# A change to a kernel

A Trainium2 kernel in raw Bass. Each change is traced through the code before it is run; then its result is given, and at the end why.

## The inputs

From the reference program:

~~~python
D_MODEL = 1024
BATCH = 1
SEQ = 1024
DEPTH = 1
DEC_BATCH = 8
DEC_SEQ = 8
PAST_LEN = 8192
PAGE_SIZE = 128
D_LRU = D_MODEL // 2
LRU_HEADS = 8
LRU_HD = D_LRU // LRU_HEADS
LRU_CONV = 4
LRU_C = 8.0
D_SC = D_MODEL // 4
SC_CONV = 3
MEM_HEADS = 4
MEM_HD = (D_MODEL // 4) // MEM_HEADS
D_MEM = MEM_HEADS * MEM_HD
N_MEM = 256
D_MIX = D_LRU + D_SC + D_MEM
D_IN = 2 * D_LRU + 3 * D_SC + D_MEM
PEER_HEADS = 8
N_KEYS = 128
N_EXPERTS = N_KEYS * N_KEYS
PEER_DK = 256
PEER_TOPK = 16
PEER_BLOCK = 128
LN_EPS = 1e-5
RMS_EPS = 1e-6
DEEPNORM_ALPHA = (2.0 * DEPTH) ** 0.25
DEEPNORM_BETA = (8.0 * DEPTH) ** -0.25
kernel_name = 'hymba_rglru_shortconv_peer_step'
~~~

The reference program's inputs, by name, type and shape:

~~~text
x_prompt: float32 [1, 1024, 1024]
x_sample: float32 [8, 8, 1024]
mem_prompt: float32 [1, 256, 1024]
cache_mem_k: float32 [1, 8, 256, 4, 64]
cache_mem_v: float32 [1, 8, 256, 4, 64]
state_lru_conv: float32 [1, 8, 3, 512]
state_lru_h: float32 [1, 8, 512]
state_sc_conv: float32 [1, 8, 2, 256]
w_in: float32 [1, 1024, 2048]
lru_conv_w: float32 [1, 4, 512]
lru_conv_b: float32 [1, 512]
w_rg_a: float32 [1, 8, 64, 64]
b_rg_a: float32 [1, 512]
w_rg_x: float32 [1, 8, 64, 64]
b_rg_x: float32 [1, 512]
lru_lambda: float32 [1, 512]
sc_conv_w: float32 [1, 3, 256]
w_mem_kv: float32 [1, 1024, 512]
g_lru: float32 [1, 512]
g_sc: float32 [1, 256]
g_mem: float32 [1, 256]
w_out: float32 [1, 1024, 1024]
ln1_g: float32 [1, 1024]
ln1_b: float32 [1, 1024]
peer_wq: float32 [1, 1024, 2048]
peer_keys: float32 [1, 8, 2, 128, 128]
peer_u: float32 [1, 16384, 1024]
peer_v: float32 [1, 16384, 1024]
ln2_g: float32 [1, 1024]
ln2_b: float32 [1, 1024]
~~~

## The kernel

This version passes the check below. Parts that the changes do not touch are left out, as marked.

~~~python
import numpy as np
import concourse.bass as bass
from concourse import mybir
F32 = mybir.dt.float32
U32 = mybir.dt.uint32
ALU = mybir.AluOpType
ACT = mybir.ActivationFunctionType
AX = mybir.AxisListType
P = 128
D = 1024
KD = D // P
SEQ, SB, SS = 1024, 8, 8
NS = SB * SS
NT = SEQ + NS
NTD = NT + NS
BLOCKS = [(0, 384), (384, 384), (768, 320)]
LASTP = SEQ - 768
D_LRU, D_SC, D_MEM = 512, 256, 256
CL, CS, CM = D_LRU // P, D_SC // P, D_MEM // P
HD, MH, NM = 64, 4, 256
MC = NM // P
LRU_CONV, SC_CONV = 4, 3
PH, DK, NK, TOPK = 8, 128, 128, 16
SIDES = 2 * PH
SLOTS = PH * TOPK
TILES = SEQ // P
RING = 8
SETS = 4
COLS = 8
HALF = D // 2
WIN = 3
ALPHA = 2.0 ** 0.25
LN_EPS, RMS_EPS = 1e-5, 1e-6
LRU_C = 8.0
LOW = -3.0e38
PARAMS = [("conv_w", LRU_CONV * CL), ("conv_b", CL), ("b_a", CL), ("b_x", CL), ("lam", CL),
          ("sc_w", SC_CONV * CS), ("g", CL + CS + CM), ("h0", CL * SB)]
PCOL, NPAR = {}, 0
for _n, _w in PARAMS:
    PCOL[_n] = NPAR
    NPAR += _w
STATES = [("conv_p", CL * 3), ("h_p", CL), ("sc_p", CS * 2), ("conv_s", CL * SB * 3), ("h_s", CL * SB),
          ("sc_s", CS * SB * 2)]
SCOL, NST = {}, 0
for _n, _w in STATES:
    SCOL[_n] = NST
    NST += _w
PASSES = [(0, [0]), (0, [1]), (0, [2, 3])] + [(t, [0, 1, 2, 3]) for t in range(1, TILES)] + [(TILES, [0, 1])]
GROUPS_OF = [(t, c, m, ks) for t, ks in PASSES for m in range(8) for c in range(4)]
SLOT = [(t, c, m, k, g, i) for g, (t, c, m, ks) in enumerate(GROUPS_OF) for i, k in enumerate(ks)]
NSLOT = len(SLOT)
TILE_END = [max(n for n in range(NSLOT) if SLOT[n][0] == t) + 1 for t in range(TILES + 1)]
UNIT = [(t, k) for t in range(TILES + 1) for k in range(4 if t < TILES else 2)]
NUNIT = len(UNIT)
def window(u):
    t, k = UNIT[u]
    if t == 0:
        return (None, (0, 32), (32, 16), (48, 16))[k]
    if t == 1:
        return 64 + 16 * k, 16
    return 128 * (t - 1) + 32 * k, 32
AT = {window(u)[0]: u for u in range(1, NUNIT)}
class Carver:
    def __init__(self, arena, at):
        self.arena, self.at = arena, at
    def take(self, cols):
        a = self.arena[:, self.at:self.at + cols]
        self.at += cols
        return a
class Chain:
    def __init__(self, eng, sem):
        self.eng, self.sem, self.n = eng, sem, 0
    def did(self, ins):
        ins.then_inc(self.sem, 1)
        self.n += 1
        return self.n
    def wait(self):
        self.eng.wait_ge(self.sem, self.n)
    def link(self, ins):
        self.did(ins)
        self.wait()
    def restart(self):
        self.eng.sem_clear(self.sem)
        self.n = 0
def build(nc, A, O):
    ctx = []
    def sem(name):
        s = nc.semaphore(name)
        ctx.append(s)
        return s.__enter__()
    def sb(name, shape, dt=F32):
        t = nc.sbuf_tensor(name, shape, dt)
        ctx.append(t)
        return t.__enter__()
    ARENA = 50560
    arena_t = sb("arena", [P, ARENA])
    arena = arena_t[:, :]
    w = Carver(arena, 0)
# ... lines 99 to 146 left out
    n = Carver(arena, c.at)
    xt, x1o, x1To = [None, None], [None, None], [None, None]
    xt[1], x1o[1], x1To[1], xt[0], x1o[0], x1To[0] = (n.take(D) for _ in range(6))
    rep0 = c.take(D)
    sel = c.take(8 * P + 8 * 32)
    sel_s = sel[:, 0:8 * P].rearrange("p (m q) -> p m q", m=8)
    masks = sel[:, 8 * P:].rearrange("p (m q) -> p m q", m=8)
    c.at = n.at - 3 * D
    xrep = [rep0, c.take(D)]
    x1b = [x1b0, c.take(D)]
    x1Tn = c.take(D).rearrange("p (k t) -> p k t", k=KD)
    assert max(x.at for x in (r, b, c, n)) <= ARENA, [x.at for x in (r, b, c, n)]
    consts = sb("consts", [P, 2 * P + TOPK])
    ident, ones = (consts[:, i * P:(i + 1) * P] for i in range(2))
    iota16 = consts[:, 2 * P:2 * P + TOPK]
    par = sb("par", [P, NPAR])
    hb = sb("hb", [P, 8 * CL])
    st = sb("st", [P, NST])
    scst = sb("scst", [P, CS * SB * 2])
    cvst = sb("cvst", [P, CL * SB * 3])
    small = sb("small", [P, 64])
    eps = sb("eps", [P, 2])
    bst = sb("bst", [P, 12])
    mv = sb("mv", [P, 4])
    mvr = sb("mvr", [P, 4])
    bsr = sb("bsr", [P, 12])
    val = sb("val", [P, 4 * TOPK])
    idx = sb("idx", [P, 4 * TOPK], U32)
    idxf = sb("idxf", [P, 4 * TOPK])
    top = sb("top", [P, 2 * TOPK])
    ci = sb("ci", [P, 2 * TOPK], U32)
    ch = sb("ch", [P, 4 * TOPK], U32)
    ef = sb("ef", [P, 4 * TOPK])
    eg = sb("eg", [P, 2 * 2 * TOPK])
    den = sb("den", [P, 4])
    idxT = [sb(f"idxT{i}", [P, 4 * 32], U32) for i in range(2)]
    gT = [sb(f"gT{i}", [P, 4 * 32]) for i in range(2)]
    acts = sb("acts", [P, COLS])
    gel = sb("gel", [P, COLS])
    wt = sb("wt", [P, COLS])
    wset = [sb(f"wset{i}", [P, 32]) for i in range(SETS)]
    pt = nc.psum_tensor("ps", [P, 8 * 512], F32)
    ctx.append(pt)
    ps = pt.__enter__()
    bank = [ps[:, i * 512:(i + 1) * 512] for i in range(8)]
    ld = {k: sem("ld_" + k) for k in ("consts", "par", "cvst", "scst", "wrg", "memT", "wkv", "ln", "ckT", "cv",
                                      "wout", "wq", "keys", "x1T0", "x1T", "sel")}
    ld_x1b = [sem(f"ld_x1b{i}") for i in range(2)]
    ld_xT = [sem(f"ld_xT{i}") for i in range(3)]
    ld_win = [sem(f"ld_win{i}") for i in range(WIN)]
    ld_xt = [sem(f"ld_xt{i}") for i in range(2)]
    st_kv, st_state, st_y = sem("st_kv"), sem("st_state"), sem("st_y")
    st_x1 = [sem(f"st_x1_{i}") for i in range(2)]
    st_x1T = [sem(f"st_x1T_{i}") for i in range(2)]
    proj_done, evac_done = sem("proj_done"), sem("evac_done")
    kv_done, kv_copied, kt_done, kt_copied = sem("kv_done"), sem("kv_copied"), sem("kt_done"), sem("kt_copied")
    conv_done, gate_mm, gate_ev, tau_done = sem("conv_done"), sem("gate_mm"), sem("gate_ev"), sem("tau_done")
    q_ready, root_done, y_done, sq_done = sem("q_ready"), sem("root_done"), sem("y_done"), sem("sq_done")
    rms_mm, rms_root, norm_done, prep_done, uexp_done = (sem("rms_mm"), sem("rms_root"), sem("norm_done"),
                                                        sem("prep_done"), sem("uexp_done"))
    s_mm, s_max, s_exp, s_norm, t_mm, t_copied, pv_mm, ym_done = (
        sem("s_mm"), sem("s_max"), sem("s_exp"), sem("s_norm"), sem("t_mm"), sem("t_copied"), sem("pv_mm"),
        sem("ym_done"))
    q2_ready, stt_mm, stt_cp, mixer_done = sem("q2_ready"), sem("stt_mm"), sem("stt_cp"), sem("mixer_done")
    op_mm, z_done, var_done, sd_done, x1_done, xt_mm, xt_cp = (
        sem("op_mm"), sem("z_done"), sem("var_done"), sem("sd_done"), sem("x1_done"), sem("xt_mm"), sem("xt_cp"))
    dve_c = sem("dve_chain")
    q_mm, q_cp, k_mm, r_in, r_exp, e_ready, g_ready, sel_mm, idx_ready, gT_ready = (
        sem("q_mm"), sem("q_cp"), sem("k_mm"), sem("r_in"), sem("r_exp"), sem("e_ready"), sem("g_ready"),
        sem("sel_mm"), sem("idx_ready"), sem("gT_ready"))
    gath = [sem(f"gath{i}") for i in range(RING)]
    xr_mm, xr_cp, dots, gelus, weights, sets, used, res_done = (
        sem("xr_mm"), sem("xr_cp"), sem("dots"), sem("gelus"), sem("weights"), sem("sets"), sem("used"),
        sem("res_done"))
    yo_ready, v2_done, sd2_done = sem("yo_ready"), sem("v2_done"), sem("sd2_done")
    def pcol(name, i):
        return par[:, PCOL[name] + i:PCOL[name] + i + 1]
    UNITS = [("q", 0, [2 * CL + 3 * CS, 2 * CL + 3 * CS + 1])] + \
            [("lru", i, [i, CL + i]) for i in range(CL)] + \
            [("sc", i, [2 * CL + 2 * CS + i, 2 * CL + i, 2 * CL + CS + i]) for i in range(CS)]
    MORDER = [mm for _, _, ms in UNITS for mm in ms]
    JOB0 = [3 * sum(len(x[2]) for x in UNITS[:k]) for k in range(len(UNITS) + 1)]
    NU = len(UNITS)
    K_LRU, K_SC = 1, 1 + CL
    STEPS = 2 * TILES
    ROUNDS = STEPS + 6
    SUMS = [CL + CS + i for i in range(CM)] + list(range(CL + CS))
    GROUPS = [(0, CM, D_MEM), (CM, CM + CL, D_LRU), (CM + CL, CM + CL + CS, D_SC)]
    NL = TILES + 1
    def abank(j):
        return bank[5 + j % 3]
    def attention_round(job):
        n = job - JOB0[K_LRU]
        return n if 0 <= n < ROUNDS else None
    def seg(buf, halo):
        return buf[:, 0:halo + SEQ], buf[:, halo + SEQ:].rearrange("p (s t) -> p s t", s=SB)
    xlp, xls = seg(xl, 3)
    cxp, cxs = seg(cx, 2)
    def tok(buf):
        return buf[:, 0:SEQ], buf[:, SEQ:NT].rearrange("p (s t) -> p s t", s=SB)
    block = nc.Block()
    ctx.append(block)
    block = block.__enter__()
    xr = ps[:, 6 * 512:8 * 512]
    ybank = ps[:, 0:D]
    qbank, kbank = bank[2], bank[3]
    def quad(t, c):
        return (c if t < TILES else c % 2), ((c + 2) % 4 if t < TILES else c % 2 + 2)
    def per(u):
        return 1 if window(u)[1] == 32 else 2
    def piece_step(u, i):
        return 1 + i // per(u)
    P_SUB, P_GATE = 13, 17
    FINISH = 4
    def exp_step(u):
        return piece_step(u, P_SUB) + 1
    def sel_step(u):
        return piece_step(u, P_GATE) + 2
    @block.sync
    def _(sp):
        def load(name, dst, src):
            sp.dma_start(dst, src).then_inc(ld[name] if isinstance(name, str) else name, 16)
        HP = P // 2
        def load_x1(t):
            r0 = t * P
            sp.dma_start(x1b[t % 2][:, 0:HALF], O["x1"][r0:r0 + P, 0:HALF]).then_inc(ld_x1b[t % 2], 16)
            sp.dma_start(x1b[t % 2][0:HP, HALF:], O["x1"][r0 + HP:r0 + P, HALF:]).then_inc(ld_x1b[t % 2], 16)
            sp.dma_start(x1b[t % 2][HP:P, HALF:], O["x1"][r0:r0 + HP, HALF:]).then_inc(ld_x1b[t % 2], 16)
        def store_y(t):
            r0 = t * P
            if t < TILES:
                sp.dma_start(O["y"][r0:r0 + P, 0:HALF], yout[:, 0:HALF]).then_inc(st_y, 16)
                sp.dma_start(O["y"][r0 + HP:r0 + P, HALF:], yout[0:HP, HALF:]).then_inc(st_y, 16)
            else:
                sp.dma_start(O["y"][r0:r0 + HP, 0:HALF], yout[0:HP, 0:HALF]).then_inc(st_y, 16)
            sp.dma_start(O["y"][r0:r0 + HP, HALF:], yout[HP:P, HALF:]).then_inc(st_y, 16)
        load("consts", consts[:, :], A["consts"])
        load("par", par[:, :], A["par"])
# ... lines 285 to 294 left out
        for c_ in range(MC):
            sp.dma_start(O["kv"][c_ * P:(c_ + 1) * P, :], kv_v[:, c_, :]).then_inc(st_kv, 16)
        load("ckT", ckT, A["ckT"])
        load("cv", cv, A["cv"])
        for i in range(WIN, len(MORDER)):
            sp.wait_ge(proj_done, 3 * (i - WIN + 1))
            load(ld_win[i % WIN], win[i % WIN], A["w_in"][MORDER[i]])
# ... lines 302 to 327 left out
        for i in range(2):
            cnt = len(range(i, NL, 2))
            sp.wait_ge(st_x1[i], 16 * cnt)
            sp.wait_ge(st_x1T[i], 16 * cnt)
        def load_x1T(t):
            load("x1T", x1Tn, O["x1T"][t * P:(t + 1) * P, :].rearrange("p (k t) -> p k t", k=KD))
        load_x1T(1)
        load_x1(1)
        sp.wait_ge(st_state, 16)
        sp.wait_ge(q_mm, UNIT.index((1, 3)) + 1)
        load_x1T(2)
        for t in range(1, TILES + 2):
            sp.wait_ge(res_done, t)
            if t < TILES:
                load_x1(t + 1)
            sp.wait_ge(yo_ready, t)
            store_y(t - 1)
            if t + 2 <= TILES:
                sp.wait_ge(q_mm, UNIT.index((t + 1, 3)) + 1)
                load_x1T(t + 2)
        sp.wait_ge(st_y, 48 * TILES + 32)
    @block.gpsimd
    def _(pool):
        pool.wait_ge(op_mm, NL)
        for n in range(NSLOT):
            t, c_, m_, k, _, _ = SLOT[n]
            if n >= RING:
                pool.wait_ge(used, n - RING + 1)
            pool.wait_ge(idx_ready, UNIT.index((t, k)) + 1)
            col = k * 32 + c_ * 8 + m_
            pool.indirect_dma_start(
                out=ring[n % RING], out_offset=None, in_=A["uv"],
                in_offset=bass.IndirectOffsetOnAxis(ap=idxT[t % 2][:, col:col + 1], axis=0))\
                .then_inc(gath[n % RING], 16)
    @block.tensor
    def _(pe):
        mm = nc.tensor.matmul
        pe.wait_ge(ld["consts"], 16)
        pe.wait_ge(ld["memT"], 16)
        pe.wait_ge(ld["wkv"], 16)
        for c_ in range(MC):
            for k in range(KD):
                last = mm(bank[c_], memT[:, k, c_ * P:(c_ + 1) * P], wkv[:, k, :], start=k == 0, stop=k == KD - 1)
            last.then_inc(kv_done, 1)
        for e in range(CM):
# ... lines 373 to 377 left out
        def project(k, after):
            job = JOB0[k]
            for mm_ in UNITS[k][2]:
                i = MORDER.index(mm_)
                pe.wait_ge(ld_win[i % WIN], 16 * (i // WIN + 1))
                for bi, (t0, tn) in enumerate(BLOCKS):
# ... lines 384 to 387 left out
                    for kk in range(KD):
                        last = mm(bank[job % 3][:, 0:tn], win[i % WIN][:, kk, :], xT[:, kk, t0:t0 + tn],
                                  start=kk == 0, stop=kk == KD - 1)
                    last.then_inc(proj_done, 1)
                    after(job)
                    job += 1
        def gates(c_):
            if c_ == 0:
                pe.wait_ge(ld["wrg"], 16)
            pe.wait_ge(conv_done, c_ + 1)
            for bi, (t0, tn) in enumerate(BLOCKS):
                for g in range(2):
                    job = (c_ * 3 + bi) * 2 + g
                    if job >= 2:
                        pe.wait_ge(gate_ev, job - 1)
                    mm(bank[3 + g][:, 0:tn], wrg_v[:, c_, g, :], xc[c_ % 2][:, t0:t0 + tn], start=True, stop=True)\
                        .then_inc(gate_mm, 1)
        def sumsq(n):
            group = [g for g in range(3) if GROUPS[g][0] <= n < GROUPS[g][1]][0]
            first, last_ = n == GROUPS[group][0], n == GROUPS[group][1] - 1
            pe.wait_ge(sq_done, n + 1)
            if first and group:
                pe.wait_ge(rms_root, group)
            for bi, (t0, tn) in enumerate(BLOCKS):
                l_ = mm(bank[5 + bi][:, 0:tn], ones, sq[:, t0:t0 + tn], start=first, stop=last_)
            l_.then_inc(rms_mm, 1)
        def transposes(j):
            pe.wait_ge(s_norm, j + 1)
            for i in range(2 * MC):
                last = nc.tensor.transpose(abank(j)[:, i * P:(i + 1) * P], prob[j % 2][:, i * P:(i + 1) * P], ident)
            last.then_inc(t_mm, 1)
        def scores(j):
            t, g = j // 2, j % 2
            if j == 0:
                pe.wait_ge(evac_done, JOB0[1])
            if j >= 3:
                pe.wait_ge(ym_done, j - 2)
            for hp in range(CM):
                last = mm(abank(j)[:, hp * NM:(hp + 1) * NM], qT[g * HD:(g + 1) * HD, hp, t * P:(t + 1) * P],
                          kT[g * HD:(g + 1) * HD, hp, :], start=True, stop=True)
            last.then_inc(s_mm, 1)
        def values(j):
            g = j % 2
            pe.wait_ge(t_copied, j + 1)
            pv = probT[j % 2].rearrange("p (h c t) -> p h c t", h=CM, c=MC)
            for hp in range(CM):
                h = g + 2 * hp
                for c_ in range(MC):
                    last = mm(abank(j)[g * HD:(g + 1) * HD, hp * P:(hp + 1) * P],
                              kv_v[:, c_, D_MEM + h * HD:D_MEM + (h + 1) * HD], pv[:, hp, c_, :],
                              start=c_ == 0, stop=c_ == MC - 1)
            last.then_inc(pv_mm, 1)
        def sample_scores_T():
            pe.wait_ge(ym_done, STEPS - 1)
            pe.wait_ge(q2_ready, 1)
            pe.wait_ge(ld["ckT"], 16)
            sT = abank(STEPS + 1).rearrange("p (g c h b t) -> p g c h b t", g=2, c=MC, h=CM, b=SB)
            for c_ in range(MC):
                for hp in range(CM):
                    for b_ in range(SB):
                        last = mm(sT[:, :, c_, hp, b_, :], ckT[:, b_, hp, c_ * P:(c_ + 1) * P], q2[:, hp, b_, :, :],
                                  start=True, stop=True)
            last.then_inc(stt_mm, 1)
        def sample_scores():
            pe.wait_ge(stt_cp, 1)
            for i in range(2 * MC):
                last = nc.tensor.transpose(abank(STEPS)[:, i * P:(i + 1) * P], st_s[:, i * P:(i + 1) * P], ident)
            last.then_inc(s_mm, 1)
        def sample_values():
            pe.wait_ge(t_copied, STEPS + 1)
            pe.wait_ge(ld["cv"], 16)
            pv = probT[STEPS % 2].rearrange("p (g c h b t) -> p g c h b t", g=2, c=MC, h=CM, b=SB)
            out_ = abank(STEPS)[:, 0:CM * 2 * NS].rearrange("p (h g b t) -> p h g b t", h=CM, g=2, b=SB)
            for hp in range(CM):
                for b_ in range(SB):
                    for c_ in range(MC):
                        last = mm(out_[:, hp, :, b_, :], cv[:, b_, c_, hp * P:(hp + 1) * P], pv[:, :, c_, hp, b_, :],
                                  start=c_ == 0, stop=c_ == MC - 1)
            last.then_inc(pv_mm, 1)
# ... lines 467 to 481 left out
        def after(job):
            if attention_round(job) is not None:
                attend(attention_round(job))
            n = job - JOB0[K_SC]
            if n >= 5 and n % 3 == 2:
                sumsq(n // 3 - 1)
        for k in range(NU):
            project(k, after)
            if K_LRU < k <= K_SC:
                gates(k - 1 - K_LRU)
        for n in range(2 * 3 - 1, len(SUMS)):
            sumsq(n)
        pe.wait_ge(ld["wout"], 16)
        pe.wait_ge(evac_done, JOB0[NU])
        def turn_x1(t):
            pe.wait_ge(x1_done, t + 1)
            if t >= 1:
                pe.wait_ge(xt_cp, t)
            for k in range(KD):
                last = nc.tensor.transpose(ps[:, 2048 + k * P:2048 + (k + 1) * P], x1o[t % 2][:, k * P:(k + 1) * P],
                                           ident)
            last.then_inc(xt_mm, 1)
        def out_project(t, n0, n1):
            for n in range(n0, n1):
                for hf in range(2):
                    last = mm(bank[(t % 2) * 2 + hf], yT[:, SUMS[n], t * P:(t + 1) * P],
                              w_out[:, SUMS[n], hf * 512:(hf + 1) * 512], start=n == 0, stop=n == KD - 1)
            if n1 == KD:
                last.then_inc(op_mm, 1)
# ... lines 511 to 521 left out
        def query(u):
            t, k = UNIT[u]
            pe.wait_ge(q_cp, u)
            if t == 0:
# ... lines 526 to 529 left out
            for si in range(4):
# ... lines 531 to 534 left out
                for side, o, n_ in parts:
                    for kk in range(KD):
                        a = (side * KD + kk) * DK
                        last = mm(qbank[:, si * P + o:si * P + o + n_], wq[:, a:a + DK], src[:, kk, 0:n_],
                                  start=kk == 0, stop=kk == KD - 1)
                if si == 3:
                    last.then_inc(q_mm, 1)
                yield
        def keyscores(u):
            t, k = UNIT[u]
            pe.wait_ge(q_cp, u + 1)
            pe.wait_ge(idx_ready, u)
            pe.wait_ge(gT_ready, u)
            for si in range(4):
                a = (4 * k + si) * NK
                if t < TILES:
                    last = mm(kbank[:, si * NK:(si + 1) * NK], qTs[:, si * P:(si + 1) * P], keysT[:, a:a + NK],
                              start=True, stop=True)
                else:
                    for half in range(2):
                        b_ = a + half * PH * NK
                        last = mm(kbank[half * NS:(half + 1) * NS, si * NK:(si + 1) * NK],
                                  qTs[:, si * P + half * NS:si * P + (half + 1) * NS], keysT[:, b_:b_ + NK],
                                  start=True, stop=True)
            last.then_inc(k_mm, 1)
        def select(u):
            pe.wait_ge(e_ready, u + 1)
            pe.wait_ge(g_ready, u + 1)
            pick = ident.rearrange("p (c j m) -> p j c m", c=4, j=4)
            for half in range(2):
                for j in range(4):
                    out_ = kbank[32 * j:32 * j + 32, half * 32:half * 32 + 32].rearrange("p (c m) -> p c m", c=4)
                    last = mm(out_, eg[:, half * 32:half * 32 + 32], pick[:, j], start=True, stop=True)
            last.then_inc(sel_mm, 1)
        def replicate(g):
            t, c_, m_, _ = GROUPS_OF[g]
            if g >= 1:
                pe.wait_ge(xr_cp, g)
            if g == 0:
                pe.wait_ge(ld["sel"], 16)
            pe.wait_ge(ld_x1b[t % 2], 48 * (t // 2 + 1))
            for hf in range(2):
                lo = 32 * ((c_ + 2 * hf) % 4)
                last = mm(xr[:, hf * HALF:(hf + 1) * HALF], sel_s[lo:lo + 32, m_, :],
                          x1b[t % 2][lo:lo + 32, hf * HALF:(hf + 1) * HALF], start=True, stop=True)
            last.then_inc(xr_mm, 1)
        def combine(n):
            t, c_, m_, k, g, i = SLOT[n]
            pe.wait_ge(sets, n + 1)
            quads = 4 if t < TILES else 2
            first = m_ == 0 and k == 0 and c_ < quads
            final = m_ == 7 and k == (3 if t < TILES else 1) and c_ >= 4 - quads
            if n and SLOT[n - 1][0] != t:
                pe.wait_ge(res_done, t)
            v = ring[n % RING][:, D:2 * D]
            for hf in range(2):
                r0 = 32 * quad(t, c_)[hf]
                last = mm(ps[r0:r0 + 32, hf * HALF:(hf + 1) * HALF], wset[n % SETS][:, :],
                          v[:, hf * HALF:(hf + 1) * HALF], start=first, stop=final)
            last.then_inc(used, 1)
        pe.wait_ge(ld["keys"], 16)
        pe.wait_ge(ld["wq"], 16)
        pe.wait_ge(z_done, NL - 1)
        for _ in query(0):
            pass
        keyscores(0)
        out_project(NL - 1, 0, KD)
        turn_x1(NL - 2)
        select(0)
        turn_x1(NL - 1)
        for _ in query(1):
            pass
        replicate(0)
        pe.wait_ge(z_done, NL)
        u, q_gen = 0, iter(())
        for n in range(NSLOT):
            g, i = SLOT[n][4:6]
            if i == 0 and g + 1 < len(GROUPS_OF):
                replicate(g + 1)
            if n in AT:
                u = AT[n]
                keyscores(u)
            if u:
                at = n - window(u)[0]
                if at == window(u)[1] // 4 and u + 1 < NUNIT:
                    q_gen = query(u + 1)
                next(q_gen, None)
                if at == sel_step(u):
                    select(u)
            if n >= 1:
                combine(n - 1)
        combine(NSLOT - 1)
    @block.scalar
    def _(act):
        A_ = nc.scalar.activation
        act.wait_ge(prep_done, 1)
        A_(hb[:, CL:2 * CL], hb[:, 0:CL], ACT.Exp).then_inc(uexp_done, 1)
        def evac(k, after):
            kind, c_, ms = UNITS[k]
            job = JOB0[k]
            for j in range(len(ms)):
                for bi, (t0, tn) in enumerate(BLOCKS):
                    act.wait_ge(proj_done, job + 1)
                    src = bank[job % 3][:, 0:tn]
                    if bi == 0:
                        if kind == "lru" and j == 0 and c_ >= 1:
                            act.wait_ge(conv_done, c_)
                        if kind == "lru" and j == 1 and c_ >= 2:
                            act.wait_ge(y_done, c_ - 1)
                        if kind == "sc" and j == 0 and c_ == 1:
                            act.wait_ge(ym_done, STEPS + 1)
                        if kind == "sc" and j == 1:
                            act.wait_ge(y_done, CL - 1 + c_)
                    if kind == "lru" and j == 0:
                        dst = xlp[:, 3 + t0:3 + min(t0 + tn, SEQ)]
                        if bi == 2:
                            A_(xls[:, :, 3:], src[:, LASTP:].rearrange("p (s t) -> p s t", s=SB), ACT.Copy)
                            src = src[:, 0:LASTP]
                    elif kind == "lru":
                        dst = gg[c_ % 2][:, t0:t0 + tn]
                    elif kind == "sc":
                        dst = (scx, scb, scc)[j][c_][:, t0:t0 + tn]
                    else:
                        dst = qT[:, j, t0:t0 + tn]
                    A_(dst, src, ACT.Gelu if kind == "lru" and j else ACT.Copy).then_inc(evac_done, 1)
                    after(job)
                    job += 1
        def square(n):
            y_k = SUMS[n]
            if y_k < CL + CS:
                act.wait_ge(y_done, y_k + 1)
            else:
                act.wait_ge(ym_done, STEPS + 1)
            if n >= 1:
                act.wait_ge(rms_mm, n)
            A_(sq, yT[:, y_k, 0:NT], ACT.Square).then_inc(sq_done, 1)
        def post_gates(c_):
            if c_ >= 1:
                act.wait_ge(y_done, c_)
            for bi, (t0, tn) in enumerate(BLOCKS):
                for g, (dst, bias) in enumerate(((rb, "b_a"), (ib, "b_x"))):
                    act.wait_ge(gate_mm, (c_ * 3 + bi) * 2 + g + 1)
                    A_(dst[:, t0:t0 + tn], bank[3 + g][:, 0:tn], ACT.Sigmoid, bias=pcol(bias, c_)).then_inc(gate_ev, 1)
            act.wait_ge(gate_ev, (c_ + 1) * 6)
            if c_ == 0:
                act.wait_ge(prep_done, 2)
            A_(rb, rb, ACT.Tanh, scale=hb[:, 7 * CL + c_:7 * CL + c_ + 1]).then_inc(tau_done, 1)
            if c_ >= CL - 2:
                roots(c_)
        def roots(c_):
            act.wait_ge(q_ready, c_ + 1)
            A_(qb, qb, ACT.Sqrt, scale=-1.0).then_inc(root_done, 1)
        def rms(group):
            act.wait_ge(rms_mm, GROUPS[group][1])
            for bi, (t0, tn) in enumerate(BLOCKS):
                last = A_(rmsbuf[group][:, t0:t0 + tn], bank[5 + bi][:, 0:tn], ACT.Sqrt,
                          scale=1.0 / GROUPS[group][2], bias=eps[:, 0:1])
            last.then_inc(rms_root, 1)
        act.wait_ge(kt_done, CM)
        for e in range(CM):
            A_(kT[:, e, :], bank[2 + e][:, 0:NM], ACT.Copy).then_inc(kt_copied, 1)
        act.wait_ge(ld["par"], 16)
        def exps(j):
            o = (j % 2) * 16
            act.wait_ge(s_max, j + 1)
            if j >= 2:
                act.wait_ge(t_mm, j - 1)
            for i in range(2):
                last = A_(prob[j % 2][:, i * NM:(i + 1) * NM], abank(j)[:, i * NM:(i + 1) * NM], ACT.Exp,
                          scale=HD ** -0.5, bias=small[:, o + 4 + i:o + 5 + i], accum_out=small[:, o + 8 + i:o + 9 + i])
            last.then_inc(s_exp, 1)
        def copyT(j):
            act.wait_ge(t_mm, j + 1)
            if j >= 2:
                act.wait_ge(pv_mm, j - 1)
            A_(probT[j % 2], abank(j)[:, 0:2 * NM], ACT.Copy).then_inc(t_copied, 1)
        def attend(r_):
            if 1 <= r_ < STEPS + 1:
# ... lines 713 to 715 left out
            if r_ == STEPS + 2:
                act.wait_ge(stt_mm, 1)
                act.wait_ge(pv_mm, STEPS)
                A_(st_s, abank(STEPS + 1), ACT.Copy).then_inc(stt_cp, 1)
            if r_ == STEPS + 3:
                exps(STEPS)
            if r_ == STEPS + 4:
                copyT(STEPS)
        def after(job):
            if attention_round(job) is not None:
                attend(attention_round(job))
            if job in (JOB0[K_LRU + 2] + 1, JOB0[K_LRU + 3] + 1):
                roots((job - JOB0[K_LRU]) // 6 - 2)
            n = job - JOB0[K_SC]
            if n >= 0 and n % 3 == 2:
                if n // 3 == GROUPS[0][1]:
                    rms(0)
                square(n // 3)
# ... lines 734 to 737 left out
        rms(1)
        for n in range(2 * 3, len(SUMS)):
            square(n)
        rms(2)
        def dev(t):
            act.wait_ge(var_done, t + 1)
            A_(mv[:, 2:3], mv[:, 1:2], ACT.Sqrt, bias=eps[:, 1:2]).then_inc(sd_done, 1)
        def copy_x1T(t):
            act.wait_ge(xt_mm, t + 1)
            if t >= 2:
                act.wait_ge(st_x1T[t % 2], 16 * (t // 2))
            A_(x1To[t % 2], ps[:, 2048:2048 + D], ACT.Copy).then_inc(xt_cp, 1)
        for t in range(NL - 1):
            dev(t)
            if t >= 1:
                copy_x1T(t - 1)
        def copy_q(u):
            act.wait_ge(q_mm, u + 1)
            act.wait_ge(k_mm, u)
            A_(qTs, qbank, ACT.Copy).then_inc(q_cp, 1)
        def softmax_exp(u):
            act.wait_ge(r_in, u + 1)
            A_(eg[:, 32:64], eg[:, 32:64], ACT.Exp).then_inc(r_exp, 1)
        def copy_gates(u):
            t, k = UNIT[u]
            act.wait_ge(idx_ready, u + 1)
            A_(gT[t % 2][:, k * 32:k * 32 + 32], kbank[:, 32:64], ACT.Copy).then_inc(gT_ready, 1)
        def copy_rep(g):
            act.wait_ge(xr_mm, g + 1)
            if g >= 2:
                act.wait_ge(dots, min(n for n in range(NSLOT) if SLOT[n][4] == g - 1))
            A_(xrep[g % 2], xr, ACT.Copy).then_inc(xr_cp, 1)
        def dev2(t):
            act.wait_ge(v2_done, t + 1)
            A_(mv[:, 2:3], mv[:, 1:2], ACT.Sqrt, bias=eps[:, 1:2]).then_inc(sd2_done, 1)
        copy_q(0)
        copy_x1T(NL - 2)
        softmax_exp(0)
        copy_gates(0)
        dev(NL - 1)
        copy_x1T(NL - 1)
        copy_q(1)
        act.wait_ge(z_done, NL)
        copy_rep(0)
        u = 0
        for n in range(NSLOT):
            t, c_, m_, k, g, i = SLOT[n]
            if i == min(1, len(GROUPS_OF[g][3]) - 1) and g + 1 < len(GROUPS_OF):
                copy_rep(g + 1)
            act.wait_ge(dots, n + 1)
            A_(gel[:, n % COLS:n % COLS + 1], acts[:, n % COLS:n % COLS + 1], ACT.Gelu).then_inc(gelus, 1)
            act.wait_ge(gT_ready, UNIT.index((t, k)) + 1)
            act.wait_ge(gelus, n + 1)
            col = k * 32 + c_ * 8 + m_
            A_(wt[:, n % COLS:n % COLS + 1], gel[:, n % COLS:n % COLS + 1], ACT.Copy,
               scale=gT[t % 2][:, col:col + 1]).then_inc(weights, 1)
            act.wait_ge(weights, n + 1)
            if n >= SETS:
                act.wait_ge(used, n - SETS + 1)
            A_(wset[n % SETS][:, :], masks[:, m_, :], ACT.Copy, scale=wt[:, n % COLS:n % COLS + 1]).then_inc(sets, 1)
            if n in AT:
                u = AT[n]
            if u:
                at = n - window(u)[0]
                if at == exp_step(u):
                    softmax_exp(u)
                if at == sel_step(u) + 2:
                    copy_gates(u)
                if at == window(u)[1] // 4 + 4 and u + 1 < NUNIT:
                    copy_q(u + 1)
            if t >= 1 and n - TILE_END[t - 1] == FINISH + 1:
                dev2(t - 1)
        dev2(TILES)
    @block.vector
    def _(dve):
        V = nc.vector
        chain = Chain(dve, dve_c)
        link, did = chain.link, chain.did
        did(V.memset(eps[:, 0:1], RMS_EPS))
        did(V.memset(eps[:, 1:2], LN_EPS))
        chain.wait()
        dve.wait_ge(ld["par"], 16)
        lam = par[:, PCOL["lam"]:PCOL["lam"] + CL]
        H = [hb[:, i * CL:(i + 1) * CL] for i in range(8)]
        V.scalar_tensor_tensor(H[0], lam, -1.0, lam, ALU.mult, ALU.min).then_inc(prep_done, 1)
        dve.wait_ge(uexp_done, 1)
        link(V.tensor_scalar(H[2], H[1], 2.0, None, ALU.add))
        link(V.reciprocal(H[3], H[2]))
        link(V.tensor_tensor(H[2], H[1], H[3], ALU.mult))
        link(V.tensor_tensor(H[3], H[2], H[2], ALU.mult))
        link(V.tensor_scalar(H[4], H[3], 1.0 / 17, 1.0 / 15, ALU.mult, ALU.add))
        for j in (13, 11, 9, 7, 5, 3, 1):
            link(V.tensor_tensor(H[5], H[4], H[3], ALU.mult))
            link(V.tensor_scalar(H[4], H[5], 1.0 / j, None, ALU.add))
        link(V.tensor_tensor(H[5], H[4], H[2], ALU.mult))
        link(V.tensor_scalar(H[6], lam, -LRU_C / 2, 0.0, ALU.mult, ALU.max))
        V.scalar_tensor_tensor(H[7], H[5], LRU_C, H[6], ALU.mult, ALU.add).then_inc(prep_done, 1)
        for c_ in range(MC):
            dve.wait_ge(kv_done, c_ + 1)
            V.tensor_copy(kv_v[:, c_, :], bank[c_]).then_inc(kv_copied, 1)
# ... lines 838 to 841 left out
        def save(name, width, c_, src, n_):
            dst = st[:, SCOL[name] + c_ * width:SCOL[name] + (c_ + 1) * width]
            if n_:
                dst = dst.rearrange("p (s t) -> p s t", s=SB)
            return V.tensor_copy(dst, src)
# ... lines 847 to 860 left out
        def conv(c_, between):
            did(V.tensor_copy(xls[:, :, 0:3],
                              cvst[:, c_ * SB * 3:(c_ + 1) * SB * 3].rearrange("p (s t) -> p s t", s=SB)))
            chain.wait()
            dve.wait_ge(evac_done, JOB0[K_LRU + c_] + 3)
            did(save("conv_p", 3, c_, xlp[:, SEQ:SEQ + 3], 0))
            did(save("conv_s", SB * 3, c_, xls[:, :, SS:SS + 3], 1))
            if c_ >= 2:
                dve.wait_ge(y_done, c_ - 1)
                dve.wait_ge(gate_mm, (c_ - 1) * 6)
            taps(xc[c_ % 2], xl, 3, "conv_w", c_, pcol("conv_b", c_), between)
            dve.nop().then_inc(conv_done, 1)
# ... lines 873 to 913 left out
        def norm(group):
            dve.wait_ge(rms_root, group + 1)
            link(V.reciprocal(rmsbuf[group], rmsbuf[group]))
            for k in SUMS[GROUPS[group][0]:GROUPS[group][1]]:
                did(V.scalar_tensor_tensor(yT[:, k, 0:NT], yT[:, k, 0:NT], pcol("g", k), rmsbuf[group], ALU.mult,
                                           ALU.mult))
            if group == 2:
                chain.wait()
                link(V.tensor_copy(yT[:, :, NT:NTD], yT[:, :, SEQ:NT]))
            chain.wait()
            dve.nop().then_inc(norm_done, 1)
        def biases(j):
            o = (j % 2) * 16
            dve.wait_ge(s_mm, j + 1)
            link(V.tensor_reduce(small[:, o:o + 2], abank(j).rearrange("p (h m) -> p h m", h=2), AX.X, ALU.max))
            V.tensor_scalar(small[:, o + 4:o + 6], small[:, o:o + 2], -HD ** -0.5, None, ALU.mult).then_inc(s_max, 1)
        def normalize(j):
            o = (j % 2) * 16
            dve.wait_ge(s_exp, j + 1)
            link(V.reciprocal(small[:, o + 12:o + 14], small[:, o + 8:o + 10]))
            for i in range(2):
                pr = prob[j % 2][:, i * NM:(i + 1) * NM]
                did(V.tensor_scalar(pr, pr, small[:, o + 12 + i:o + 13 + i], None, ALU.mult))
            chain.wait()
            dve.nop().then_inc(s_norm, 1)
        def take_y(j):
            lo, t = (j % 2) * HD, j // 2
            dve.wait_ge(pv_mm, j + 1)
            V.tensor_copy(yT[lo:lo + HD, CL + CS:, t * P:(t + 1) * P],
                          abank(j)[lo:lo + HD, 0:CM * P].rearrange("p (c t) -> p c t", c=CM)).then_inc(ym_done, 1)
        def split_queries():
            dve.wait_ge(evac_done, JOB0[1])
            link(V.memset(rmsb[:, 0:CM * SB * 2 * SS], 0.0))
            for g in range(2):
                lo = g * HD
                for hp in range(CM):
                    did(V.tensor_copy(q2[lo:lo + HD, hp, :, g, :],
                                      qT[lo:lo + HD, hp, SEQ:NT].rearrange("p (b t) -> p b t", b=SB)))
            chain.wait()
            dve.nop().then_inc(q2_ready, 1)
        def take_sample_y():
            dve.wait_ge(pv_mm, STEPS + 1)
            out_ = abank(STEPS)[:, 0:CM * 2 * NS].rearrange("p (h g n) -> p h g n", h=CM, g=2)
            for g in range(2):
                did(V.tensor_copy(yT[g * HD:(g + 1) * HD, CL + CS:, SEQ:NT], out_[g * HD:(g + 1) * HD, :, g, :]))
            chain.wait()
            dve.nop().then_inc(ym_done, 1)
# ... lines 961 to 975 left out
        for c_ in range(CL):
# ... lines 977 to 983 left out
        for c_ in (CL - 2, CL - 1):
# ... lines 985 to 991 left out
        def layernorm(x_, psum, z, dst, gi, var_sem, sd_sem, tile, zsem):
            ins = V.scalar_tensor_tensor(z, x_, ALPHA, psum, ALU.mult, ALU.add)
            link(ins)
            dve.nop().then_inc(zsem, 1)
            for hf in range(2):
                did(V.bn_stats(bst[:, hf * 6:(hf + 1) * 6], z[:, hf * 512:(hf + 1) * 512]))
            chain.wait()
            link(V.bn_aggr(mv[:, 0:2], bst[:, :]))
# ... lines 1000 to 1005 left out
        def layernorm1(t):
            dve.wait_ge(op_mm, t + 1)
            dve.wait_ge(ld_xt[t % 2], 16 * (t // 2 + 1))
            if t >= 2:
                dve.wait_ge(st_x1[t % 2], 16 * (t // 2))
                dve.wait_ge(xt_mm, t - 1)
            layernorm(xt[t % 2], ps[:, (t % 2) * D:(t % 2 + 1) * D], x1o[t % 2], x1o[t % 2], 0, var_done, sd_done, t,
                      z_done)
            dve.nop().then_inc(x1_done, 1)
# ... lines 1015 to 1017 left out
        def top16(scr_, src, vals, inds):
            link(V.max(vals[:, 0:8], src))
            did(V.max_index(inds[:, 0:8], vals[:, 0:8], src))
            did(V.match_replace(scr_, vals[:, 0:8], src, LOW))
            yield
            chain.wait()
            link(V.max(vals[:, 8:16], scr_))
            did(V.max_index(inds[:, 8:16], vals[:, 8:16], scr_))
            yield
        def route(u):
            dve.wait_ge(k_mm, u + 1)
            for si in range(4):
                for _ in top16(scr[:, 0:NK], kbank[:, si * NK:(si + 1) * NK], val[:, si * TOPK:(si + 1) * TOPK],
                               idx[:, si * TOPK:(si + 1) * TOPK]):
                    yield
            chain.wait()
            did(V.tensor_copy(idxf[:, :], idx[:, :]))
            v4 = val[:, :].rearrange("p (h s k) -> p h s k", h=2, s=2)
            c4 = cand.rearrange("p (h i j) -> p h i j", h=2, i=TOPK)
            did(V.tensor_tensor(c4, v4[:, :, 0, :].unsqueeze(3).broadcast_to([P, 2, TOPK, TOPK]),
                                v4[:, :, 1, :].unsqueeze(2).broadcast_to([P, 2, TOPK, TOPK]), ALU.add))
            yield
            chain.wait()
            for h in range(2):
                for _ in top16(scr, cand[:, h * 256:(h + 1) * 256], top[:, h * TOPK:(h + 1) * TOPK],
                               ci[:, h * TOPK:(h + 1) * TOPK]):
                    yield
            chain.wait()
            ch4 = ch[:, :].rearrange("p (h s k) -> p h s k", h=2, s=2)
            ci3 = ci[:, :].rearrange("p (h k) -> p h k", h=2)
            did(V.tensor_scalar(ch4[:, :, 0, :], ci3, 4, None, ALU.logical_shift_right))
            did(V.tensor_scalar(ch4[:, :, 1, :], ci3, TOPK - 1, None, ALU.bitwise_and))
            t3 = top[:, :].rearrange("p (h k) -> p h k", h=2)
            e3 = eg[:, 32:64].rearrange("p (h k) -> p h k", h=2)
            if u >= 1:
                dve.wait_ge(sel_mm, u)
            V.tensor_tensor(e3, t3, t3[:, :, 0:1].broadcast_to([P, 2, TOPK]), ALU.subtract).then_inc(r_in, 1)
            yield
            chain.wait()
            o3 = onehot.rearrange("p (q r) -> p q r", q=4 * TOPK)
            did(V.tensor_tensor(o3, ch[:, :].unsqueeze(2).broadcast_to([P, 4 * TOPK, TOPK]),
                                iota16.unsqueeze(1).broadcast_to([P, 4 * TOPK, TOPK]), ALU.is_equal))
            yield
            chain.wait()
            o4 = onehot.rearrange("p (q k r) -> p q k r", q=4, k=TOPK)
            did(V.tensor_tensor(o4, o4, idxf[:, :].rearrange("p (q r) -> p q r", q=4).unsqueeze(2)
                                .broadcast_to([P, 4, TOPK, TOPK]), ALU.mult))
            yield
            chain.wait()
            link(V.tensor_reduce(ef[:, :], o3, AX.X, ALU.add))
            f4 = ef[:, :].rearrange("p (h s k) -> p h s k", h=2, s=2)
            V.scalar_tensor_tensor(eg[:, 0:32].rearrange("p (h k) -> p h k", h=2), f4[:, :, 0, :], float(NK),
                                   f4[:, :, 1, :], ALU.mult, ALU.add).then_inc(e_ready, 1)
            yield
            dve.wait_ge(r_exp, u + 1)
            link(V.tensor_reduce(den[:, 0:2], e3, AX.X, ALU.add))
            link(V.reciprocal(den[:, 2:4], den[:, 0:2]))
            V.tensor_tensor(e3, e3, den[:, 2:4].unsqueeze(2).broadcast_to([P, 2, TOPK]), ALU.mult)\
                .then_inc(g_ready, 1)
            yield
        def copy_idx(u):
            t, k = UNIT[u]
            dve.wait_ge(sel_mm, u + 1)
            V.tensor_copy(idxT[t % 2][:, k * 32:k * 32 + 32], kbank[:, 0:32]).then_inc(idx_ready, 1)
        HP = P // 2
        def finish(t):
            dve.wait_ge(used, TILE_END[t])
            dve.wait_ge(st_y, 48 * t)
            did(V.scalar_tensor_tensor(yout, x1b[t % 2], ALPHA, ybank, ALU.mult, ALU.add))
            chain.wait()
            dve.nop().then_inc(res_done, 1)
            yield
            for hf in range(2):
                did(V.bn_stats(bst[:, hf * 6:(hf + 1) * 6], yout[:, hf * HALF:(hf + 1) * HALF]))
            chain.wait()
            did(V.tensor_copy(bsr[:, 0:6], bst[:, 0:6]))
            did(V.tensor_copy(bsr[0:HP, 6:12], bst[HP:P, 6:12]))
            did(V.tensor_copy(bsr[HP:P, 6:12], bst[0:HP, 6:12]))
            chain.wait()
            link(V.bn_aggr(mv[:, 0:2], bsr[:, :]))
            dve.nop().then_inc(v2_done, 1)
            yield
            dve.wait_ge(sd2_done, t + 1)
            link(V.reciprocal(mv[:, 3:4], mv[:, 2:3]))
            did(V.tensor_copy(mvr[0:HP, :], mv[HP:P, :]))
            did(V.tensor_copy(mvr[HP:P, :], mv[0:HP, :]))
            chain.wait()
            yield
            for hf, s_ in ((0, mv), (1, mvr)):
                z = yout[:, hf * HALF:(hf + 1) * HALF]
                did(V.scalar_tensor_tensor(z, z, s_[:, 0:1], ln_v[:, 2, hf * HALF:(hf + 1) * HALF], ALU.subtract,
                                           ALU.mult))
            yield
            chain.wait()
            for hf, s_ in ((0, mv), (1, mvr)):
                z = yout[:, hf * HALF:(hf + 1) * HALF]
                did(V.scalar_tensor_tensor(z, z, s_[:, 3:4], ln_v[:, 3, hf * HALF:(hf + 1) * HALF], ALU.mult,
                                           ALU.add))
            chain.wait()
            dve.nop().then_inc(yo_ready, 1)
            yield
        for _ in route(0):
            pass
        copy_idx(0)
        layernorm1(NL - 1)
        u, pieces, closing = 0, iter(()), iter(())
        for n in range(NSLOT):
            t, c_, m_, k, g, i = SLOT[n]
            if i == 0:
                dve.wait_ge(xr_cp, g + 1)
            if n >= COLS:
                dve.wait_ge(gelus, n - COLS + 1)
            dve.wait_ge(gath[n % RING], 16 * (n // RING + 1))
            V.tensor_tensor_reduce(out=ring[n % RING][:, 0:D], in0=ring[n % RING][:, 0:D], in1=xrep[g % 2], scale=1.0,
                                   scalar=0.0, op0=ALU.mult, op1=ALU.add,
                                   accum_out=acts[:, n % COLS:n % COLS + 1]).then_inc(dots, 1)
            if t >= 1 and n - TILE_END[t - 1] == 2:
                closing = finish(t - 1)
                next(closing)
            elif t >= 1 and n - TILE_END[t - 1] >= FINISH:
                if n - TILE_END[t - 1] != FINISH + 1:
                    next(closing, None)
            if n in AT:
                u = AT[n]
                pieces = route(u)
            elif u:
                at = n - window(u)[0]
                for _ in range(per(u)):
                    next(pieces, None)
                if at == sel_step(u) + 1:
                    copy_idx(u)
        for _ in finish(TILES):
            pass
    for x in reversed(ctx):
        x.__exit__(None, None, None)
INPUTS = ["consts", "sel", "par", "cvst", "scst", "wrg", "memT", "wkv", "w_in", "xT", "w_out", "ln", "ckT", "cv", "x_tok",
          "wq", "keys", "uv"]
def kernel(**inp):
    import concourse.bacc as bacc
    from concourse.bass_utils import run_bass_kernel_spmd
    i = {k: np.asarray(v) for k, v in inp.items()}
    def cols(v, n):
        v = v.reshape(-1, n, P)
        return np.ascontiguousarray(v.transpose(2, 1, 0).reshape(P, -1))
    xs = i["x_sample"].reshape(NS, D)
    x_tok = np.concatenate([i["x_prompt"][0], xs, xs])
    xT = np.concatenate([i["x_prompt"][0], xs]).T
    def by_k(m):
        return np.ascontiguousarray(m.reshape(-1, P, m.shape[1]).transpose(1, 0, 2))
    wrg = np.zeros((P, CL, 2, P), np.float32)
    for g, name in enumerate(("w_rg_a", "w_rg_x")):
        for h in range(2 * CL):
            lo = HD * (h % 2)
            wrg[lo:lo + HD, h // 2, g, lo:lo + HD] = i[name][0, h]
    par = np.concatenate([
        cols(i["lru_conv_w"][0], CL), cols(i["lru_conv_b"][0], CL), cols(i["b_rg_a"][0], CL),
        cols(i["b_rg_x"][0], CL), cols(i["lru_lambda"][0], CL), cols(i["sc_conv_w"][0], CS),
        cols(i["g_lru"][0], CL), cols(i["g_sc"][0], CS), cols(i["g_mem"][0], CM),
        cols(i["state_lru_h"][0], CL)], axis=1)
    consts = np.concatenate([np.eye(P), np.ones((P, P)), np.tile(np.arange(TOPK), (P, 1))], axis=1).astype(np.float32)
    row, m8, j4, c32 = np.arange(P), np.arange(8), np.arange(P) // 32, np.arange(32)
    sel_s = (row % 32)[:, None, None] == (8 * j4)[None, None, :] + m8[None, :, None]
    masks = c32[None, None, :] == (8 * j4)[:, None, None] + m8[None, :, None]
    sel = np.concatenate([sel_s.reshape(P, -1), masks.reshape(P, -1)], axis=1).astype(np.float32)
    w_in = i["w_in"][0].reshape(KD, P, -1, P).transpose(2, 1, 0, 3)
    ck = i["cache_mem_k"][0].reshape(SB, NM, CM, P).transpose(3, 0, 2, 1)
# ... lines 1184 to 1198 left out
    for name in INPUTS:
        arr = np.ascontiguousarray(arrays[name], dtype=np.float32)
        feeds["in_" + name] = arr
        A[name] = nc.dram_tensor("in_" + name, arr.shape, F32, kind="ExternalInput").ap()
    O = {}
    for name, shape in (("kv", (NM, 2 * D_MEM)), ("states", (P, NST)), ("y", (NT, D))):
        O[name] = nc.dram_tensor("out_" + name, shape, F32, kind="ExternalOutput").ap()
    for name in ("x1", "x1T"):
        O[name] = nc.dram_tensor("scratch_" + name, ((TILES + 1) * P, D), F32).ap()
# ... lines 1208 to 1210 left out
    def state(name, n, *rest):
        w = n * int(np.prod(rest, dtype=int))
        v = st[:, SCOL[name]:SCOL[name] + w].reshape(P, n, *rest)
        axes = list(range(2, 2 + len(rest))) + [1, 0]
        return np.ascontiguousarray(v.transpose(axes)).reshape(*rest, n * P)
    return (
# ... lines 1217 to 1221 left out
~~~

## The check

Each version is built for the chip and then run in the instruction-level simulator with its race detector on. The run must end, and the outputs must be finite and agree with the reference within bounds. A version can fail by a data race, a semaphore race, a deadlock, NaN or inf, wrong values, a read of memory that it has not written, or a refusal by the build. The simulator fills memory that was never written with NaN and refuses most reads of bytes that still belong to an earlier tile.

## Change 1, to the kernel above

~~~diff
--- before.py
+++ after.py
@@ -25,7 +25,7 @@
 SLOTS = PH * TOPK
 TILES = SEQ // P
 RING = 8
-SETS = 4
+LAG = 4
 COLS = 8
 HALF = D // 2
 WIN = 3
@@ -184,7 +184,7 @@
     acts = sb("acts", [P, COLS])
     gel = sb("gel", [P, COLS])
     wt = sb("wt", [P, COLS])
-    wset = [sb(f"wset{i}", [P, 32]) for i in range(SETS)]
+    wset = [sb(f"wset{i}", [P, 4 * 32]) for i in range(2)]
     pt = nc.psum_tensor("ps", [P, 8 * 512], F32)
     ctx.append(pt)
     ps = pt.__enter__()
@@ -215,8 +215,8 @@
         sem("q_mm"), sem("q_cp"), sem("k_mm"), sem("r_in"), sem("r_exp"), sem("e_ready"), sem("g_ready"),
         sem("sel_mm"), sem("idx_ready"), sem("gT_ready"))
     gath = [sem(f"gath{i}") for i in range(RING)]
-    xr_mm, xr_cp, dots, gelus, weights, sets, used, res_done = (
-        sem("xr_mm"), sem("xr_cp"), sem("dots"), sem("gelus"), sem("weights"), sem("sets"), sem("used"),
+    xr_mm, xr_cp, dots, gelus, sets, used, res_done = (
+        sem("xr_mm"), sem("xr_cp"), sem("dots"), sem("gelus"), sem("sets"), sem("used"),
         sem("res_done"))
     yo_ready, v2_done, sd2_done = sem("yo_ready"), sem("v2_done"), sem("sd2_done")
     def pcol(name, i):
@@ -580,7 +580,7 @@
             last.then_inc(xr_mm, 1)
         def combine(n):
             t, c_, m_, k, g, i = SLOT[n]
-            pe.wait_ge(sets, n + 1)
+            pe.wait_ge(sets, g + 1)
             quads = 4 if t < TILES else 2
             first = m_ == 0 and k == 0 and c_ < quads
             final = m_ == 7 and k == (3 if t < TILES else 1) and c_ >= 4 - quads
@@ -589,7 +589,7 @@
             v = ring[n % RING][:, D:2 * D]
             for hf in range(2):
                 r0 = 32 * quad(t, c_)[hf]
-                last = mm(ps[r0:r0 + 32, hf * HALF:(hf + 1) * HALF], wset[n % SETS][:, :],
+                last = mm(ps[r0:r0 + 32, hf * HALF:(hf + 1) * HALF], wset[g % 2][:, 32 * i:32 * i + 32],
                           v[:, hf * HALF:(hf + 1) * HALF], start=first, stop=final)
             last.then_inc(used, 1)
         pe.wait_ge(ld["keys"], 16)
@@ -621,9 +621,10 @@
                 next(q_gen, None)
                 if at == sel_step(u):
                     select(u)
-            if n >= 1:
-                combine(n - 1)
-        combine(NSLOT - 1)
+            if n >= LAG:
+                combine(n - LAG)
+        for n in range(NSLOT - LAG, NSLOT):
+            combine(n)
     @block.scalar
     def _(act):
         A_ = nc.scalar.activation
@@ -784,17 +785,10 @@
             t, c_, m_, k, g, i = SLOT[n]
             if i == min(1, len(GROUPS_OF[g][3]) - 1) and g + 1 < len(GROUPS_OF):
                 copy_rep(g + 1)
-            act.wait_ge(dots, n + 1)
-            A_(gel[:, n % COLS:n % COLS + 1], acts[:, n % COLS:n % COLS + 1], ACT.Gelu).then_inc(gelus, 1)
-            act.wait_ge(gT_ready, UNIT.index((t, k)) + 1)
-            act.wait_ge(gelus, n + 1)
-            col = k * 32 + c_ * 8 + m_
-            A_(wt[:, n % COLS:n % COLS + 1], gel[:, n % COLS:n % COLS + 1], ACT.Copy,
-               scale=gT[t % 2][:, col:col + 1]).then_inc(weights, 1)
-            act.wait_ge(weights, n + 1)
-            if n >= SETS:
-                act.wait_ge(used, n - SETS + 1)
-            A_(wset[n % SETS][:, :], masks[:, m_, :], ACT.Copy, scale=wt[:, n % COLS:n % COLS + 1]).then_inc(sets, 1)
+            if i == len(GROUPS_OF[g][3]) - 1:
+                o = 4 * (g % 2)
+                act.wait_ge(dots, n + 1)
+                A_(gel[:, o:o + i + 1], acts[:, o:o + i + 1], ACT.Gelu).then_inc(gelus, 1)
             if n in AT:
                 u = AT[n]
             if u:
@@ -1116,6 +1110,19 @@
             chain.wait()
             dve.nop().then_inc(yo_ready, 1)
             yield
+        def weigh(n):
+            t, c_, m_, k, g, i = SLOT[n]
+            o, w_ = 4 * (g % 2), i + 1
+            col = (k - i) * 32 + c_ * 8 + m_
+            gates = gT[t % 2][:, col:col + 32 * i + 1:32]
+            dve.wait_ge(gT_ready, UNIT.index((t, k)) + 1)
+            dve.wait_ge(gelus, g + 1)
+            link(V.tensor_tensor(wt[:, o:o + w_], gel[:, o:o + w_], gates, ALU.mult))
+            if g >= 2:
+                dve.wait_ge(used, n - i - len(GROUPS_OF[g - 1][3]))
+            V.tensor_tensor(wset[g % 2][:, 0:32 * w_].rearrange("p (i q) -> p i q", q=32),
+                            masks[:, m_, :].unsqueeze(1).broadcast_to([P, w_, 32]),
+                            wt[:, o:o + w_].unsqueeze(2).broadcast_to([P, w_, 32]), ALU.mult).then_inc(sets, 1)
         for _ in route(0):
             pass
         copy_idx(0)
@@ -1125,12 +1132,12 @@
             t, c_, m_, k, g, i = SLOT[n]
             if i == 0:
                 dve.wait_ge(xr_cp, g + 1)
-            if n >= COLS:
-                dve.wait_ge(gelus, n - COLS + 1)
             dve.wait_ge(gath[n % RING], 16 * (n // RING + 1))
             V.tensor_tensor_reduce(out=ring[n % RING][:, 0:D], in0=ring[n % RING][:, 0:D], in1=xrep[g % 2], scale=1.0,
                                    scalar=0.0, op0=ALU.mult, op1=ALU.add,
-                                   accum_out=acts[:, n % COLS:n % COLS + 1]).then_inc(dots, 1)
+                                   accum_out=acts[:, 4 * (g % 2) + i:4 * (g % 2) + i + 1]).then_inc(dots, 1)
+            if i == len(GROUPS_OF[g][3]) - 1:
+                weigh(n)
             if t >= 1 and n - TILE_END[t - 1] == 2:
                 closing = finish(t - 1)
                 next(closing)
~~~

### Trace

1. The hunks, in order.
   - Constants: `SETS = 4` becomes `LAG = 4`.
   - `wset`: four `[P, 32]` buffers become two `[P, 128]` buffers.
   - Semaphores: `weights` is dropped; `sets` now counts groups.
   - PE `combine`: waits `sets >= g + 1` and reads `wset[g % 2][:, 32*i:32*i+32]`.
   - PE loop: combines `n - LAG` instead of `n - 1`, with a tail for the last four.
   - ACT loop: one Gelu per group on columns `4*(g%2)` onward; the weight and mask copies are gone, with their waits on `gT_ready`, `gelus`, `weights` and `used`.
   - DVE: new `weigh(n)` writes `wt` and `wset`.
   - DVE loop: loses `wait_ge(gelus, n - COLS + 1)`, writes `acts` at `4*(g%2)+i`, and calls `weigh(n)` at each group's last slot, before `finish` and the `route` pieces.

2. Space and names. `wset` goes from 4 x 128 B to 2 x 512 B per partition, which is small growth. No printed line still uses `SETS` or `weights`. Group sizes come from `PASSES`: groups 0-31 and 32-63 hold one slot each, groups 64-95 two, then four for tiles 1 to 7, and two for tile 8. So `i <= 3` and `32*i+32 <= 128`; both halves of the 8-column buffers hold four. The tail runs combine(NSLOT-4) to combine(NSLOT-1), so every slot is combined exactly once.

3. Operands of `weigh`. The gate slice starts at `(k - i)*32 + c_*8 + m_` with step 32 and `i+1` entries; for k=3, i=3, c=3, m=7 it covers 31, 63, 95, 127, inside 128 columns. For the group `[2, 3]` at i=1, k-i=2, which is the first unit of the group. All are fp32 SBUF operands of VectorE, each with a full partition range, so no quadrant mismatch arises. The broadcasts are step-0 reads in the form `route` also uses for `c4`.

4. Who writes what `weigh` reads? `gel` comes from ACT, and `wait_ge(gelus, g + 1)` covers it, since there is one Gelu per group. `gT` is covered by `gT_ready` up to the last unit of the group. `masks` arrives by `ld["sel"]`; PE waits on it in `replicate(0)`, ACT's `copy_rep(0)` waits `xr_mm`, and DVE waits `xr_cp`, so the load precedes DVE's read.

5. Reuse of `acts` and `gel`. Could the TTR of group g overwrite a column that Gelu g-2 still reads? DVE has passed `wait_ge(gelus, g - 1)` inside `weigh` of g-2, so no. Could Gelu g overwrite `gel` under `weigh` of g-2? Gelu g waits for `dots` of group g, which follow the linked wt multiply of g-2. Both close.

6. Reuse of `wset[g % 2]`. The wait is `used >= n - i - len(GROUPS_OF[g-1][3])`, the first slot number of group g-1, so all of group g-2 has been combined. The memory is safe. But it makes DVE wait for PE, so progress has to be traced.

7. Four-slot groups. Let group g start at s. Behind another four-slot group, `weigh` at slot s+3 needs `used >= s - 4`, hence combine(s-5), which PE runs at iteration s-1. The gather of slot s+3 needs `used >= s - 4` too. PE is not asked to run ahead of DVE there.

8. One-slot groups, n = g. `weigh(n)` needs `used >= n - 1`, so combine(n-2) must be done. PE reaches combine(n-2) only at iteration n+2, since it combines `n - LAG`. PE must therefore get through everything in iterations n+1 and n+2 ahead of that combine while DVE is held at slot n.

9. First test, n=2: `weigh(2)` needs `used >= 1`, combine(0), PE iteration 4. There `replicate(5)` needs `xr_cp >= 5`, so copy_rep(4). ACT does copy_rep(4) at the start of its iteration 3; it needs `xr_mm >= 5` (replicate(4), PE iteration 3) and `dots >= 3`, which TTR 2 supplied before `weigh(2)`. combine(0) needs `sets >= 1`, given by weigh(0). This passes, and the replicate chain closes similarly for later n.

10. What else does PE do before a combine? In an iteration it runs `keyscores` at a window's start, `query` steps, and:
   `if at == sel_step(u): select(u)`
   All come before `if n >= LAG: combine(n - LAG)`. `select(u)` waits `e_ready >= u + 1` and `g_ready >= u + 1`, both from DVE's `route`.

11. Numbers for u=1. `window(1)` is (0, 32), so `AT[0] = 1`, `per(1) = 1`, and `piece_step(1, 17) = 18`, giving `sel_step(1) = 20`. PE calls `select(1)` at n=20, ahead of combine(16).

12. On which DVE slot is `g_ready` raised to 2? The yields of `route`: pieces 0-7 are four `top16` calls of two, piece 8 the candidates, pieces 9-12 two more `top16`, piece 13 `r_in`, 14 and 15 the one-hots, 16 `e_ready`, 17 `g_ready`. This matches `P_SUB, P_GATE = 13, 17`. DVE creates the generator at slot 0 and runs one piece per slot from slot 1, so piece 17 runs at slot 18. In that iteration the pieces come after `weigh(18)`.

13. `weigh(18)`: g=18, i=0, and group 17 holds one slot, so the wait is `used >= 18 - 0 - 1 = 17`. The seventeenth increment is combine(16). PE at the end of iteration 19 has done combine(15), so `used` is 16. At iteration 20 `select(1)` stands before combine(16) and waits `g_ready >= 2`, while `g_ready` is 1 from `route(0)`.

14. Can anything else release it? `used` is incremented only in `combine`, and `g_ready` only in `route`; each sits behind the other's blocked wait in an in-order instruction stream. ACT can finish `softmax_exp(1)` at slot 15 after `r_in` from DVE slot 14, and do the Gelu of slot 18, so `gelus` reaches 19 and DVE does get as far as the `used` wait. ACT then stops at slot 19 on `dots >= 20`. Gathers through slot 23 can be issued, which helps neither side. The cycle is closed on every schedule.

15. Could an earlier slot fail differently? Before slot 18 PE has only `keyscores(1)` at slot 0, replicate, the combines and the steps of `query(2)`, started at at=8. Its visible wait `q_cp >= 2` is met by copy_q(1) before the loop, and `copy_q(2)` on ACT at at=12 needs `k_mm >= 2` from `keyscores(1)` at slot 0. Lines of `query` are left out, but that hunk does not touch them. The write of `wt` for g follows the `wset` multiply of g-2 that read it, with the linked `wt` multiply of g-1, and so a wait, between. Nothing else is found before slot 18.

16. Weighing. Buffer reuse, indices and operands close. The order of progress does not: DVE slot 18 waits for combine(16), PE waits in `select(1)` for the gate piece that DVE would run later in slot 18. This is certain and depends on no timing, so the forecast is a hang in the first window of the expert loop.

Verdict before the run: it deadlocks (chance of passing: 3 in 100).

### Result

The version deadlocked.

~~~text
DeadlockException: Deadlock detected!
simulate(): machine quiescent with 45 timeline(s) still parked — deadlock:
  core 0 I-13759: parked on SemWait { wait: SyncWait { sync_type: semaphore, id: 192, ant_name: Some("dots"), wait_mode: sem_ge_imm, wait_value: Some(20), wait_reg: None }, receive_overhead_ns: 8 }
  core 0 I-16719: parked on SemWait { wait: SyncWait { sync_type: semaphore, id: 195, ant_name: Some("used"), wait_mode: sem_ge_imm, wait_value: Some(17), wait_reg: None }, receive_overhead_ns: 7 }
  core 0 I-168: parked on SemWait { wait: SyncWait { sync_type: semaphore, id: 172, ant_name: Some("q_mm"), wait_mode: sem_ge_imm, wait_value: Some(8), wait_reg: None }, receive_overhead_ns: 0 }
  core 0 I-363: parked on SemWait { wait: SyncWait { sync_type: semaphore, id: 195, ant_name: Some("used"), wait_mode: sem_ge_imm, wait_value: Some(17), wait_reg: None }, receive_overhead_ns: 8 }
  core 0 I-7041: parked on SemWait { wait: SyncWait { sync_type: semaphore, id: 178, ant_name: Some("g_ready"), wait_mode: sem_ge_imm, wait_value: Some(2), wait_reg: None }, receive_overhead_ns: 29 }
[cut]
~~~

## Trying a fix

Step 13 found this cycle: DVE is parked at `used` 17 in `weigh(18)`, PE at `g_ready` 2 in `select(1)`, and ACT's `dots` 20 follows. `combine(16)` has its weights but stands behind the select; the repair must place `combine(n - LAG)` before the routing calls, keeping the buffers and `LAG`.

~~~diff
--- before.py
+++ after.py
@@ -612,4 +612,6 @@
             if i == 0 and g + 1 < len(GROUPS_OF):
                 replicate(g + 1)
+            if n >= LAG:
+                combine(n - LAG)
             if n in AT:
                 u = AT[n]
@@ -622,6 +624,4 @@
                 if at == sel_step(u):
                     select(u)
-            if n >= LAG:
-                combine(n - LAG)
         for n in range(NSLOT - LAG, NSLOT):
             combine(n)
~~~

At PE iteration 20 combine(16) needs only `sets >= 17`, already raised, so `weigh(18)` passes and `g_ready` reaches 2 for `select(1)`. The 16-slot windows close likewise. `finish` at `TILE_END + 2` needs a combine of PE iteration `TILE_END + 3`, before which no select stands. No space or count changes. The remaining risk is a race the hang hid, or a left-out wait in `query`. Chance of passing: 85 in 100.

The patched version passed the check.

The run confirms that combining ahead of `keyscores`, the `query` step and `select` closes the cycle, and neither a race nor a second hang appeared; the patched version was not run on a chip. It cures the fault and keeps `LAG`, the grouped Gelu and the two `wset` buffers. It gives up the routing matmuls' place ahead of the combine in each iteration. The word "must" in the try is too strong: in the printed code, calling `weigh(n)` after the `route` pieces of its slot would also let `g_ready` reach 2 before the wait of `weigh(18)`. That order was not run.

## Why change 1 failed

A buffer-reuse wait may name only a release that its consumer reaches without work that stands behind that wait. For one-slot groups `weigh(n)` asks for combine(n-2), which PE with `LAG = 4` issues in iteration n+2, so nothing before that combine may need DVE work later than `weigh(n)`. The rule comes from the in-order instruction streams.

Before the change ACT held the reuse wait, `act.wait_ge(used, n - SETS + 1)`. It asked at slot n for combine(n-4), which PE, one slot behind, issued in iteration n-3. A `select` in that iteration waits for a `route` piece of DVE slot n-5, which does not stand behind the wait of ACT slot n.

A chip would hang as well (not run): the waits close on every schedule, and the Trainium skill's page on debugging hangs lists an unsatisfiable set of semaphore waits as a cause.

The trace in hindsight. Steps 11 to 14 decided it, by counting `sel_step(1)`, the piece that raises `g_ready`, and the `used` value that slot 18 asks for. Step 9 tested only the start of the replicate chain and asserted the rest; recounted, replicate(21) needs copy_rep(20), which ACT reaches with `dots` at 19, so PE does arrive at `select(1)`. Step 15 rested partly on left-out lines of `query`; the result settles that nothing there stopped PE earlier. The patched version ran to the end with that step's order for `wt` unchanged.

To carry over. When a change moves a buffer-reuse wait onto another engine and delays its consumer, recount the semaphore at the smallest group size, and check that no wait placed before the consumer's release depends on work behind the new wait.
